# A change to a kernel

A Trainium2 kernel in Tile. Each change is traced through the code before it is run; then its result is given, and at the end why.

## The inputs

From the reference program:

~~~python
D_MODEL = 1024
BATCH = 1
SEQ = 1024
DEPTH = 1
DEC_BATCH = 8
DEC_SEQ = 1
PAST_LEN = 8192
PAGE_SIZE = 128
D_INNER_M = 2 * D_MODEL
P_M = 64
H_M = D_INNER_M // P_M
G_M = 4
HG_M = H_M // G_M
N_M = 128
CONV_M = D_INNER_M + 2 * G_M * N_M
H_G = 8
DK = 128
DV = 128
CONV_G = 2 * H_G * DK + H_G * DV
CONV_K = 4
CHUNK = 64
D_FF = ((8 * D_MODEL // 3 + 255) // 256) * 256
PLE_DIM = 256
DT_MIN = 0.001
DT_MAX = 0.1
EPS = 1e-6
IN_SIZES = (D_INNER_M, CONV_M, H_M, CONV_G, H_G * DV, H_G, H_G, 2 * D_MODEL)
N_IN = sum(IN_SIZES)
kernel_name = "hybrid_ssd_gdn_gated_merge_step"
_drawn_inputs = setup_inputs
def setup_inputs(seed: int = 0) -> dict:
    key = jax.random.key(seed)
    ks = iter(jax.random.split(key, 48))
    f32 = jnp.float32
    def nrm(shape, scale):
        return jax.random.normal(next(ks), shape, f32) * scale
    def gain(shape):
        return 1.0 + nrm(shape, 0.02)
    def dt_bias(shape):
        u = jax.random.uniform(next(ks), shape, f32)
        dt = jnp.exp(u * (math.log(DT_MAX) - math.log(DT_MIN)) + math.log(DT_MIN))
        return dt + jnp.log(-jnp.expm1(-dt))
    def a_log(shape):
        return jnp.log(jax.random.uniform(next(ks), shape, f32, 1.0, 16.0))
    L = DEPTH
    return {
        "x_prompt": nrm((BATCH, SEQ, D_MODEL), 1.0),
        "x_sample": nrm((DEC_BATCH, DEC_SEQ, D_MODEL), 1.0),
        "p_prompt": nrm((DEPTH, BATCH, SEQ, PLE_DIM), 1.0),
        "p_sample": nrm((DEPTH, DEC_BATCH, DEC_SEQ, PLE_DIM), 1.0),
        "state_ssm": nrm((DEPTH, DEC_BATCH, H_M, P_M, N_M), 0.1),
        "state_ssm_conv": nrm((DEPTH, DEC_BATCH, CONV_K - 1, CONV_M), 1.0),
        "state_gdn": nrm((DEPTH, DEC_BATCH, H_G, DK, DV), 0.1),
        "state_gdn_conv": nrm((DEPTH, DEC_BATCH, CONV_K - 1, CONV_G), 1.0),
        "norm_mix": gain((L, D_MODEL)),
        "w_in": nrm((L, D_MODEL, N_IN), D_MODEL ** -0.5),
        "ssm_conv_w": nrm((L, CONV_K, CONV_M), CONV_K ** -0.5),
        "ssm_conv_b": nrm((L, CONV_M), 0.01),
        "ssm_dt_bias": dt_bias((L, H_M)),
        "ssm_a_log": a_log((L, H_M)),
        "ssm_d": 1.0 + nrm((L, H_M), 0.1),
        "ssm_norm": gain((L, D_INNER_M)),
        "gdn_conv_w": nrm((L, CONV_K, CONV_G), CONV_K ** -0.5),
        "gdn_dt_bias": dt_bias((L, H_G)),
        "gdn_a_log": a_log((L, H_G)),
        "gdn_norm": gain((L, DV)),
        "w_branch_ssm": nrm((L, D_INNER_M, D_MODEL), D_INNER_M ** -0.5),
        "w_branch_gdn": nrm((L, H_G * DV, D_MODEL), (H_G * DV) ** -0.5),
        "w_out": nrm((L, D_MODEL, D_MODEL), D_MODEL ** -0.5),
        "norm_ffn": gain((L, D_MODEL)),
        "w_ffn_in": nrm((L, D_MODEL, 2 * D_FF), D_MODEL ** -0.5),
        "w_ffn_out": nrm((L, D_FF, D_MODEL), D_FF ** -0.5),
        "norm_pl": gain((L, D_MODEL)),
        "w_pl_gate": nrm((L, D_MODEL, D_MODEL), D_MODEL ** -0.5),
        "w_pl_proj": nrm((L, PLE_DIM, D_MODEL), PLE_DIM ** -0.5),
        "norm_final": gain((D_MODEL,)),
    }
def setup_inputs(seed=0):
    import zlib
    import numpy as np
    out = dict(_drawn_inputs(seed))
    spreads = {}
    factors = {'ssm_conv_b': 3.012,
     'ssm_norm': 5.667,
     'gdn_norm': 8.0,
     'norm_ffn': 4.778,
     'norm_pl': 8.0,
     'norm_final': 2.919}
    for name, (base, spread) in spreads.items():
        noise = np.random.default_rng([zlib.crc32(name.encode()), seed]).standard_normal(out[name].shape)
        drawn = base * np.exp(spread * noise) if base else spread * noise
        out[name] = __import__('jax').numpy.asarray(drawn.astype(out[name].dtype))
    for name, factor in factors.items():
        out[name] = (out[name] * factor).astype(out[name].dtype)
    return out
~~~

## The kernel

This version passes the check below. Parts that the changes do not touch are left out, as marked.

~~~python
from contextlib import ExitStack
import concourse.bass as bass
import concourse.tile as tile
from concourse import mybir
from concourse._compat import with_exitstack
from concourse.masks import make_identity
F32 = mybir.dt.float32
F32R = mybir.dt.float32r
AF = mybir.ActivationFunctionType
ALU = mybir.AluOpType
AX = mybir.AxisListType
PSUM = bass.MemoryType.PSUM
DRAM = bass.MemoryType.DRAM
P = 128
D = 1024
KD = 8
NP = 1024
NB = 8
NT = NP + NB
CHUNKS = ((0, 344), (344, 344), (688, 344))
C = 128
NC = NP // C
EPS = 1e-6
COL_Z, COL_X, COL_B, COL_C = 0, 2048, 4096, 4608
COL_DT, COL_Q, COL_K, COL_V = 5120, 5152, 6176, 7200
COL_G, COL_BETA, COL_A, COL_M = 8224, 9248, 9256, 9264
DFF = 2816
NF = DFF // P
R_B, R_A, NR = 32, 64, 72
NM0 = 2
RAWW = 3 + NP + 4 * NB
CONVN = RAWW - 3
# ... lines 33 to 41 left out
):
    nc = tc.nc
    V, S, G, TE = nc.vector, nc.scalar, nc.gpsimd, nc.tensor
    dma = nc.sync.dma_start
    w_in, w_branch_ssm, w_branch_gdn, w_out = w_in[0], w_branch_ssm[0], w_branch_gdn[0], w_out[0]
    w_ffn_in, w_ffn_out, w_pl_gate, w_pl_proj = w_ffn_in[0], w_ffn_out[0], w_pl_gate[0], w_pl_proj[0]
    cp = ctx.enter_context(tc.tile_pool(name="cp", bufs=1, reuse_waits="tile"))
    wp = ctx.enter_context(tc.tile_pool(name="wp", bufs=2, reuse_waits="tile"))
    slab = ctx.enter_context(tc.tile_pool(name="slab", bufs=1, reuse_waits="tile"))
    dr = ctx.enter_context(tc.tile_pool(name="dr", bufs=1, space=DRAM))
    pd = ctx.enter_context(tc.tile_pool(name="pd", bufs=3, space=PSUM))
    pt = ctx.enter_context(tc.tile_pool(name="pt", bufs=2, space=PSUM))
    py = ctx.enter_context(tc.tile_pool(name="py", bufs=2, space=PSUM))
    pz = ctx.enter_context(tc.tile_pool(name="pz", bufs=1, space=PSUM))
    def bc(ap, axis, shape):
        return ap.unsqueeze(axis).to_broadcast(shape)
    def mm(o, l, r, start=True, stop=True):
        TE.matmul(o, l, r, start=start, stop=stop)
    ident = cp.tile([P, P], F32, name="ident")
    make_identity(nc, ident)
    ones = cp.tile([P, P], F32, name="ones")
    G.memset(ones, 1.0)
    m40 = cp.tile([40, NB], F32, name="m40")
# ... lines 65 to 67 left out
    oneh = cp.tile([P, NC, NC], F32, name="oneh")
# ... lines 69 to 71 left out
    def bias_col(v, name):
        t = cp.tile([P, 1], F32, name=name)
        G.memset(t, v)
        return t
    b_eps = bias_col(EPS, "b_eps")
    b_epsq = bias_col(128.0 * EPS, "b_epsq")
    gcols = cp.tile([P, 41], F32, name="gcols")
    cwm = cp.tile([P, 120], F32, name="cwm")
    cwg = cp.tile([P, 96], F32, name="cwg")
    G_MIX, G_FFN, G_PL, G_SSM, G_GDN = 0, 8, 16, 24, 40
    def const_cols(pool):
        r0 = pool.tile([41, P], F32, name="r0")
        for src, o, n in ((norm_mix, 0, 8), (norm_ffn, 8, 8), (norm_pl, 16, 8), (ssm_norm, 24, 16), (gdn_norm, 40, 1)):
            dma(r0[o : o + n, :], src[0].rearrange("(k p) -> k p", p=P))
        r1 = pool.tile([120, P], F32, name="r1")
# ... lines 87 to 89 left out
        r2 = pool.tile([96, P], F32, name="r2")
        for j in range(4):
            dma(r2[24 * j : 24 * j + 24, :], gdn_conv_w[0][j].rearrange("(k p) -> k p", p=P))
        for r, dst, n in ((r0, gcols, 41), (r1, cwm, 120), (r2, cwg, 96)):
            t = pt.tile([P, 512], F32, name="pt")
            TE.transpose(t[:, :n], r, ident[:n, :n])
            V.tensor_copy(dst, t[:, :n])
    def gain(base, k):
        return gcols[:, base + k : base + k + 1]
    def split_raw(raw, nk):
        parts = []
        for k0 in range(0, nk, 4):
            n = min(4, nk - k0)
            wh = wp.tile([P, 4, P], F32R, name="wh", bufs=3)
            wl = wp.tile([P, 4, P], F32R, name="wl", bufs=3)
            S.copy(wh[:, :n], raw[:, k0 : k0 + n])
            V.tensor_tensor(wl[:, :n], raw[:, k0 : k0 + n], wh[:, :n].bitcast(F32), ALU.subtract)
            parts += [(wh[:, k], wl[:, k]) for k in range(n)]
        return parts
    def load_w(src, nk):
        with tc.high_priority(offset=2000):
            raw = wp.tile([P, 8, P], F32, name="wraw")
            dma(raw[:, :nk], src.rearrange("(k p) f -> p k f", p=P))
            return split_raw(raw, nk)
    def dense(wt, acts, evac):
        n = len(acts)
        for t0, tn in CHUNKS:
            ps = pd.tile([P, 512], F32, name="pd")
            o = ps[:, :tn]
            for i, (ah, al) in enumerate(acts):
                wh, wl = wt[i]
                h = ah[:, t0 : t0 + tn]
                mm(o, wh, h, i == 0, False)
                mm(o, wh, al[:, t0 : t0 + tn], False, False)
                mm(o, wl, h, False, i == n - 1)
            evac(t0, tn, o)
    def hilo(h, l, src):
        S.copy(h, src)
        V.tensor_tensor(l, src, h.bitcast(F32), ALU.subtract)
    def half_slabs(name):
        hs = [slab.tile([P, 2, 4, NT], F32R, name=f"{name}{i}", tag=f"sA{i}") for i in range(2)]
        return [(hs[k // 4][:, 0, k % 4], hs[k // 4][:, 1, k % 4]) for k in range(KD)], hs
    hacts, hs = half_slabs("h")
    wsm = wp.tile([P, 8, P], F32, name="wraw")
    G.memset(wsm, 0.0)
    with (
        tc.tile_pool(name="p0", bufs=1, side="right", reuse_waits="tile") as p0,
        tc.tile_pool(name="p0x", bufs=4, side="right", reuse_waits="tile") as p0x,
    ):
        gmix_bc = p0.tile([P, D], F32, name="gmix_bc")
        for tt in range(9):
            n = P if tt < 8 else NB
            xt = p0x.tile([P, D], F32, name="xt", bufs=9)
# ... lines 143 to 148 left out
            sq = p0x.tile([P, D], F32, name="sq")
            ss = p0x.tile([P, 1], F32, name="ss", bufs=9)
            S.activation(sq[:n], xt[:n], AF.Square, accum_out=ss[:n])
            sd = p0x.tile([P, 1], F32, name="sd", bufs=9)
            S.activation(sd[:n], ss[:n], AF.Sqrt, bias=b_eps[:n], scale=1.0 / D)
            rs = p0x.tile([P, 1], F32, name="rs", bufs=9)
            V.reciprocal(rs[:n], sd[:n])
            xn = p0x.tile([P, D], F32, name="xn")
            V.scalar_tensor_tensor(xn[:n], xt[:n], rs[:n], gmix_bc[:n], ALU.mult, ALU.mult)
            for q in range(2):
                t = pt.tile([P, 512], F32, name="pt")
# ... lines 160 to 169 left out
    acum_d = dr.tile([NR, NP], F32, name="acum_d")
    ea_d = dr.tile([NR, NP], F32, name="ea_d")
    rk_d = dr.tile([8, 16, P], F32, name="rk_d")
    rn_d = dr.tile([12, NC, P], F32, name="rn_d")
    small_d = dr.tile([4, NR * 8], F32, name="small_d")
    ktok_d = dr.tile([8, P, NC, P], F32, name="ktok_d")
    qg_d = dr.tile([8, P, NC, P], F32, name="qg_d")
    qk_d = dr.tile([8, P, NC, P], F32, name="qk_d")
    at_d = dr.tile([8, P, NC, P], F32, name="at_d")
    e_d = dr.tile([8, 4, NC, 32, 32], F32, name="e_d")
    dd_d = dr.tile([8, 4, NC, 32, 32], F32, name="dd_d")
    y_d = dr.tile([16, P, NP], F32, name="y_d")
    og_d = dr.tile([8, P, NP], F32, name="og_d")
    sg_d = dr.tile([16, P, NT], F32, name="sg_d")
    gate_d = dr.tile([8, P, NT], F32, name="gate_d")
    vb_d = dr.tile([8, P, NC, P], F32, name="vb_d")
    bcd_d = dr.tile([2, 4, NB, P], F32, name="bcd_d")
    stA = ExitStack()
    ca_ = stA.enter_context(tc.tile_pool(name="ca_", bufs=1, reuse_waits="tile"))
    colB = ca_.tile([P, NC, NR], F32, name="colB")
    colQ = ca_.tile([P, NC, NR], F32, name="colQ")
    ncolA = ca_.tile([P, NC, NR], F32, name="ncolA")
    rkc = ca_.tile([P, 8, NC], F32, name="rkc")
    colKB = ca_.tile([P, NC, 8], F32, name="colKB")
    clast = ca_.tile([P, NR, 8], F32, name="clast")
    decg = ca_.tile([P, 8, 8], F32, name="decg")
    dcol = ca_.tile([P, 16], F32, name="dcol")
    egc = ca_.tile([40, 8], F32, name="egc")
    negc = ca_.tile([40, 8], F32, name="negc")
    betac = ca_.tile([8, 8], F32, name="betac")
    dtp = ca_.tile([P, 16, NB], F32, name="dtp")
    dcp = ca_.tile([P, 16, NB], F32, name="dcp")
    xdec = ca_.tile([P, 16, NB], F32, name="xdec")
    zdec = ca_.tile([P, 16, NB], F32, name="zdec")
    bdec = ca_.tile([P, 4, NB], F32, name="bdec")
    cdec = ca_.tile([P, 4, NB], F32, name="cdec")
    kqdec = ca_.tile([P, 8, 2, NB], F32, name="kqdec")
    vdec = ca_.tile([P, 8, NB], F32, name="vdec")
    fkb = ca_.tile([P, NC, 8], F32, name="fkb")
    fkg = ca_.tile([P, NC, 8], F32, name="fkg")
    ydec = cp.tile([P, 16, NB], F32, name="ydec")
    odec = cp.tile([P, 8, NB], F32, name="odec")
    pA = ExitStack()
    mgp = pA.enter_context(tc.tile_pool(name="mgp", bufs=2, reuse_waits="tile"))
    def raw_proj(col, dst):
        t = mgp.tile([P, NT], F32, name="mg")
        dense(load_w(w_in[:, col : col + P], 8), hacts, lambda t0, tn, o: S.copy(t[:, t0 : t0 + tn], o))
        dma(dst, t)
    def mgate(j):
        raw_proj(COL_M + j * P, sg_d[j])
    with tc.tile_pool(name="pr", bufs=1, side="right", reuse_waits="tile") as pr:
        bias = pr.tile([NR, 1], F32, name="rbias")
        acol = pr.tile([NR, 1], F32, name="racol")
# ... lines 223 to 230 left out
        colA = pr.tile([P, NC, NR], F32, name="colA")
        decb = pr.tile([P, NR, 8], F32, name="decb")
        x1 = pr.tile([NR, NT], F32, name="x1")
        def ev(t0, tn, o):
            S.activation(x1[:, t0 : t0 + tn], o[:NR], AF.Identity, bias=bias)
# ... lines 236 to 238 left out
        beta = pr.tile([NR, NT], F32, name="beta")
        S.activation(beta[R_B : R_B + 8], x1[R_B : R_B + 8], AF.Sigmoid)
        ta = pr.tile([NR, NT], F32, name="ta")
        tb = pr.tile([NR, NT], F32, name="tb")
        td = pr.tile([NR, NT], F32, name="td")
        V.scalar_tensor_tensor(ta, x1, -1.0, x1, ALU.mult, ALU.max)
        S.activation(ta, ta, AF.Exp, scale=-1.0)
# ... lines 246 to 254 left out
        dtb = pr.tile([NR, NT], F32, name="dtb")
# ... lines 256 to 259 left out
        acum = pr.tile([NR, NC, C], F32, name="acum")
        one72 = pr.tile([NR, C], F32, name="one72")
# ... lines 262 to 271 left out
        sm = pr.tile([NR, 3, 8], F32, name="sm")
# ... lines 273 to 279 left out
        dtb_bc = pr.tile([P, NR, 8], F32, name="dtb_bc")
        dma(dtb_bc.rearrange("p r c -> p (r c)"), small_d[2].partition_broadcast(P))
        V.tensor_copy(decg, decb[:, R_A:NR])
        d_bc = pr.tile([P, 32], F32, name="d_bc")
# ... lines 284 to 289 left out
        for src, dst in ((acum, colA), (dtb, colB), (q1, colQ)):
            for q in range(2):
                t = pt.tile([P, 512], F32, name="pt")
# ... lines 293 to 301 left out
        s40 = pr.tile([NR, 2, 40], F32, name="s40")
# ... lines 303 to 306 left out
        t = pt.tile([P, 512], F32, name="pt")
# ... lines 308 to 313 left out
    hist_g = pC.enter_context(tc.tile_pool(name="hist_g", bufs=1, reuse_waits="tile"))
    conv = pC.enter_context(tc.tile_pool(name="conv", bufs=2, reuse_waits="tile"))
    class Branch:
        def __init__(self, hist, name, state, cw, has_bias, out_p, out_s):
            self.cw, self.bias, self.out_p, self.out_s = cw, has_bias, out_p, out_s
            self.name = name
            self.h = hist.tile([P, 24, 24], F32, name="h_" + name)
            self.tail = hist.tile([P, 24, 27], F32, name="t_" + name)
            src = state[0].rearrange("b j c -> (b j) c")
            for q in range(6):
                st = conv.tile([24, 512], F32, name="cst")
                dma(st, src[:, q * 512 : q * 512 + 512])
                t = pt.tile([P, 512], F32, name="pt")
# ... lines 327 to 329 left out
        def proj(self, t, col, out, dec):
            raw = conv.tile([P, RAWW], F32, name="raw")
# ... lines 332 to 334 left out
            def ev(t0, tn, o):
                n = min(tn, NP - t0)
                S.copy(raw[:, 3 + t0 : 3 + t0 + n], o[:, :n])
                if n < tn:
                    S.copy(rd[:, :, 3], o[:, n:])
# ... lines 340 to 342 left out
            ca = conv.tile([P, CONVN], F32, name="ca", bufs=1)
# ... lines 344 to 352 left out
        def states(self, pool):
            for q in range(6):
                t = pt.tile([P, 512], F32, name="pt")
                for k in range(4):
                    TE.transpose(t[:27, k * P : k * P + P], self.tail[:, 4 * q + k], ident)
                st = pool.tile([27, 512], F32, name="cso", tag="cst")
                S.copy(st, t[:27])
                cs = slice(q * 512, q * 512 + 512)
                dma(self.out_p[0, 0, :, cs], st[0:3])
                dma(self.out_s[0].rearrange("b j c -> (b j) c")[:, cs], st[3:])
    gdnc = Branch(hist_g, "g", state_gdn_conv, cwg, False, o_gdnc_p, o_gdnc_s)
    def gate_proj(col, out, dec, func):
        def ev(t0, tn, o):
            n = min(tn, NP - t0)
            S.activation(out[:, t0 : t0 + n], o[:, :n], func)
            if n < tn:
                S.activation(dec, o[:, n:], func)
        dense(load_w(w_in[:, col : col + P], 8), hacts, ev)
    with (
        tc.tile_pool(name="gk2", bufs=2, reuse_waits="tile") as g2,
        tc.tile_pool(name="gk1", bufs=1, reuse_waits="tile") as g1,
    ):
        def gdn_keys(h):
            kq = g2.tile([P, 2, NP], F32, name="kq")
            gdnc.proj(8 + h, COL_K + h * P, kq[:, 0], kqdec[:, h, 0])
            gdnc.proj(h, COL_Q + h * P, kq[:, 1], kqdec[:, h, 1])
            ss = g2.tile([P, 2, NC], F32, name="ss")
            for i in range(2):
                for q in range(2):
                    c4 = slice(4 * q, 4 * q + 4)
                    t = pt.tile([P, 512], F32, name="pt")
# ... lines 384 to 387 left out
                    if i == 0:
                        ktok = g2.tile([P, 4, P], F32, name="ktok")
                        S.copy(ktok, tv)
                        dma(ktok_d[h, :, c4], ktok)
                    sq = g2.tile([P, 4, P], F32, name="sq")
                    S.activation(sq, tv, AF.Square)
                    V.tensor_reduce(ss[:, i, c4], sq, AX.X, ALU.add)
            v = g1.tile([P, NP], F32, name="vt")
            gdnc.proj(16 + h, COL_V + h * P, v, vdec[:, h])
            for q in range(2):
                c4 = slice(4 * q, 4 * q + 4)
                t = pt.tile([P, 512], F32, name="pt")
# ... lines 400 to 402 left out
                vb = g2.tile([P, 4, P], F32, name="vb")
# ... lines 404 to 411 left out
            cols = g2.tile([P, 2, NC], F32, name="cols")
            V.scalar_tensor_tensor(cols[:, 0], ss[:, 0], -1.0, colB[:, :, R_B + h], ALU.mult, ALU.mult)
            V.tensor_copy(cols[:, 1], ss[:, 1])
            t = pt.tile([P, 512], F32, name="pt")
            TE.transpose(t[:16, :P], cols.rearrange("p i c -> p (i c)"), ident)
            rr = g2.tile([16, P], F32, name="rr")
            V.tensor_copy(rr, t[:16, :P])
            dma(rk_d[h], rr)
            bb = g1.tile([P, 2, NC, C], F32, name="bb")
            dma(bb.rearrange("p i c l -> p (i c l)"), rk_d[h].rearrange("r l -> (r l)").partition_broadcast(P))
            gb = g2.tile([P, NC, C], F32, name="gb")
            dma(gb.rearrange("p c l -> p (c l)"), acum_d[R_A + h].partition_broadcast(P))
            qg = g2.tile([P, NC, C], F32, name="qg")
# ... lines 425 to 438 left out
            at = g2.tile([P, NC, 2, C], F32, name="at")
            for q in range(4):
                t = py.tile([P, 512], F32, name="py")
# ... lines 442 to 453 left out
        def solve(b4):
            blk = g1.tile([P, 32, 32], F32, name="blk")
# ... lines 456 to 462 left out
            xs = g1.tile([P, 32, 32], F32, name="xs")
            tmp = g1.tile([P, 31, 31], F32, name="stmp")
# ... lines 465 to 484 left out
    with (
        tc.tile_pool(name="sa", bufs=2, reuse_waits="tile") as sa,
        tc.tile_pool(name="sw", bufs=2, reuse_waits="tile") as sw,
        tc.tile_pool(name="s1", bufs=1, reuse_waits="tile") as s1,
    ):
        def ssm_conv_group(g):
            Bt = sa.tile([P, NP], F32, name="Bt")
            ssmc.proj(16 + g, COL_B + g * P, Bt, bdec[:, g])
            Ct = sa.tile([P, NP], F32, name="Ct")
            ssmc.proj(20 + g, COL_C + g * P, Ct, cdec[:, g])
            X = []
            for i in range(4):
                xt = sa.tile([P, NP], F32, name="Xt", bufs=6)
                ssmc.proj(4 * g + i, COL_X + (4 * g + i) * P, xt, xdec[:, 4 * g + i])
                X.append(xt)
            return Bt, Ct, X
        def ssd(g, Bt, Ct, X):
            st = None
            h0 = 8 * g
            for c in range(NC):
                cs = slice(c * C, c * C + C)
                ab = sw.tile([P, 8, C], F32, name="ab")
# ... lines 507 to 512 left out
                t = pt.tile([P, 512], F32, name="pt")
# ... lines 514 to 516 left out
                xdt = sw.tile([P, 8, 64], F32, name="xdt")
                V.tensor_tensor(xdt, tv, bc(colB[:, c, h0 : h0 + 8], 2, [P, 8, 64]), ALU.mult)
                xdd = sw.tile([P, 8, 64], F32, name="xdd")
                G.tensor_tensor(xdd, xdt, bc(colQ[:, c, h0 : h0 + 8], 2, [P, 8, 64]), ALU.mult)
                t = pt.tile([P, 512], F32, name="pt")
                mm(t[:, 0:C], Bt[:, cs], Ct[:, cs])
                TE.transpose(t[:, C : 2 * C], Bt[:, cs], ident)
                bt = sw.tile([P, C], F32, name="btok")
                S.copy(bt, t[:, C : 2 * C])
                V.tensor_tensor(ab, ab, bc(t[:, 0:C], 1, [P, 8, C]), ALU.mult)
                yd = py.tile([P, 512], F32, name="py")
# ... lines 528 to 530 left out
                if c > 0:
                    yo = py.tile([P, 512], F32, name="py")
                    for i in range(4):
                        mm(yo[:, i * C : i * C + C], st[:, i * P : i * P + P], Ct[:, cs])
                    eb = sw.tile([P, 4, C], F32, name="eb")
# ... lines 536 to 538 left out
                ps = pz.tile([P, 512], F32, name="pz")
                mm(ps, bt, xdd.rearrange("p h q -> p (h q)"))
                sn = sw.tile([P, 512], F32, name="st", bufs=3)
# ... lines 542 to 557 left out
            t = pt.tile([P, 512], F32, name="pt")
            for i in range(4):
                TE.transpose(t[:, i * P : i * P + P], st[:, i * P : i * P + P], ident)
            so = s1.tile([P, 4, P], F32, name="so")
            S.copy(so.rearrange("p i n -> p (i n)"), t)
            dma(o_ssm_p[0, 0, h0 : h0 + 8].rearrange("(i a) q n -> (a q) i n", a=2), so)
        def ssm_gate(g, X):
            sqs = s1.tile([P, NP], F32, name="sqs")
            for i in range(4):
                z = sa.tile([P, NP], F32, name="zt")
# ... lines 568 to 574 left out
            t = pt.tile([P, 512], F32, name="pt")
            for c in range(NC):
                mm(t[:NC, :P], oneh[:, c], sqs[:, c * C : c * C + C], c == 0, c == NC - 1)
            rr = s1.tile([NC, P], F32, name="srr")
# ... lines 579 to 581 left out
            rb = s1.tile([P, NP], F32, name="srb")
# ... lines 583 to 598 left out
    sx = ctx.enter_context(tc.tile_pool(name="sx", bufs=1, side="right", reuse_waits="tile"))
    acc = sx.tile([P, KD, NT], F32, name="acc")
    with (
        tc.tile_pool(name="gr2", bufs=2, reuse_waits="tile") as r2,
        tc.tile_pool(name="gr1", bufs=1, reuse_waits="tile") as r1,
    ):
        EB = [r1.tile([P, 4, P], F32, name=f"EB{i}") for i in range(3)]
        DB = [r1.tile([P, 4, P], F32, name=f"DB{i}") for i in range(2)]
# ... lines 607 to 609 left out
        def quad(t):
            return t.rearrange("p (h d) -> p h d", h=4)
        def unit(b4, c):
            hs = slice(4 * b4, 4 * b4 + 4)
            eb, db = EB[(2 * c + b4) % 3], DB[b4]
            def load(src, name):
                t = r2.tile([P, 4, P], F32, name=name, bufs=3 if name == "kg" else 2)
                dma(t, src[hs, :, c].rearrange("h p l -> p h l"))
                return t
# ... lines 619 to 625 left out
            kbg = r1.tile([P, 4, P], F32, name="kbg")
            G.tensor_tensor(kbg, kg, bc(fkb[:, c, hs], 2, [P, 4, P]), ALU.mult)
            G.tensor_tensor(kg, kg, bc(fkg[:, c, hs], 2, [P, 4, P]), ALU.mult)
            t = quad(pt.tile([P, 512], F32, name="pt"))
            for h in range(4):
                mm(t[:, h], at[:, h], db[:, h])
            mt = r1.tile([P, 4, P], F32, name="mt")
            S.copy(mt, t)
            U = r2.tile([P, 4, P], F32, name="U", bufs=3)
            for it in range(3):
                src = eb if it == 0 else U
                t = quad(pt.tile([P, 512], F32, name="pt"))
# ... lines 638 to 640 left out
            t = quad(pt.tile([P, 512], F32, name="pt"))
            for h in range(4):
                mm(t[:, h], kbg[:, h], U[:, h])
            wT = r2.tile([P, 4, P], F32, name="wT")
            S.mul(wT, t, -1.0)
            s = state[b4]
            vp = quad(py.tile([P, 512], F32, name="py"))
# ... lines 648 to 651 left out
            vn = r2.tile([P, 4, P], F32, name="vn")
            S.copy(vn, vp)
            up = quad(py.tile([P, 512], F32, name="py"))
            for h in range(4):
                mm(up[:, h], kg[:, h], vn[:, h])
            s2 = r2.tile([P, 4, P], F32, name="gs", bufs=4)
# ... lines 658 to 663 left out
            po = quad(pz.tile([P, 512], F32, name="pz"))
# ... lines 665 to 668 left out
            on = r2.tile([P, 4, P], F32, name="on")
            S.activation(on, po, AF.Square)
            so = r2.tile([P, 4], F32, name="oss")
# ... lines 672 to 675 left out
            t = quad(pt.tile([P, 512], F32, name="pt"))
# ... lines 677 to 682 left out
        def norm_small(t, n, group, scale):
            sq = r1.tile([P, n, NB], F32, name=f"dsq{n}")
            V.tensor_tensor(sq, t, t, ALU.mult)
            ps = pt.tile([P, 512], F32, name="pt")
            mm(ps[:, : n * NB], ones, sq.rearrange("p t b -> p (t b)"))
            rs = r1.tile([P, n // group, NB], F32, name=f"drs{n}")
            if group == 1:
                S.activation(
                    rs, ps[:, : n * NB].rearrange("p (t b) -> p t b", b=NB), AF.Sqrt, bias=b_eps, scale=scale
                )
            else:
                V.tensor_reduce(
                    rs, ps[:, : n * NB].rearrange("p (g t b) -> p g b t", t=group, b=NB), AX.X, ALU.add
                )
                S.activation(rs, rs, AF.Sqrt, bias=b_eps, scale=scale)
            V.reciprocal(rs, rs)
            return rs
        xdtd = r1.tile([P, 16, NB], F32, name="xdtd")
        V.tensor_tensor(xdtd, xdec, dtp, ALU.mult)
        for i, src in enumerate((bdec, cdec)):
            t = pt.tile([P, 512], F32, name="pt")
            for g in range(4):
                TE.transpose(t[:NB, g * P : g * P + P], src[:, g], ident)
            btd = r2.tile([NB, 4, P], F32, name="btd", tag="sdt")
# ... lines 707 to 709 left out
        def ssm_dec(i):
            g, half, pair = i // 8, (i // 4) % 2, 4 * (i // 8) + i % 4
            bs = slice(4 * half, 4 * half + 4)
            if i % 4 == 0:
                for j in range(2):
                    bcs[j] = r1.tile([P, 4, P], F32, name=f"bc{j}")
                    dma(bcs[j], bcd_d[j, g, bs].partition_broadcast(P))
            hp = slice(2 * pair, 2 * pair + 2)
            s = r2.tile([P, 4, P], F32, name="sd", bufs=3)
            dma(s, state_ssm[0, bs, hp].rearrange("b a q n -> (a q) b n"))
            G.tensor_tensor(s, s, bc(dcp[:, pair, bs], 2, [P, 4, P]), ALU.mult)
            for b in range(4):
                bb = 4 * half + b
                V.scalar_tensor_tensor(
                    s[:, b], bcs[0][:, b], xdtd[:, pair, bb : bb + 1], s[:, b], ALU.mult, ALU.add
                )
            dma(o_ssm_s[0, bs, hp].rearrange("b a q n -> (a q) b n"), s)
            t = r2.tile([P, 4, P], F32, name="sdt")
            G.tensor_tensor(t, s, bcs[1], ALU.mult)
            V.tensor_reduce(ydec[:, pair, bs], t, AX.X, ALU.add)
        def ssm_dec_end():
            t = r1.tile([P, 16, NB], F32, name="ydt")
            V.tensor_tensor(t, xdec, bc(dcol, 2, [P, 16, NB]), ALU.mult)
            V.tensor_tensor(ydec, ydec, t, ALU.add)
            V.tensor_tensor(ydec, ydec, zdec, ALU.mult)
            rs = norm_small(ydec, 16, 4, 1.0 / 512)
            yv = ydec.rearrange("p (g t) b -> p g t b", t=4)
            V.tensor_tensor(yv, yv, bc(rs, 2, [P, 4, 4, NB]), ALU.mult)
            V.tensor_tensor(ydec, ydec, bc(gcols[:, G_SSM : G_SSM + 16], 2, [P, 16, NB]), ALU.mult)
        def gdn_dec(h):
            kqd = kqdec[:, h]
            rs = norm_small(kqd, 2, 1, 1.0)
            V.tensor_scalar(rs[:, 1], rs[:, 1], 128.0 ** -0.5, None, ALU.mult)
            V.tensor_tensor(kqd, kqd, rs, ALU.mult)
            kq40 = r1.tile([P, 40], F32, name="kq40")
            V.memset(kq40, 0.0)
            V.tensor_copy(kq40[:, 0:8], kqd[:, 0])
            V.tensor_copy(kq40[:, 32:40], kqd[:, 1])
            qkp = r1.tile([P, NB], F32, name="qkp")
            V.tensor_tensor(qkp, kqd[:, 0], kqd[:, 1], ALU.mult)
            t = pt.tile([P, 512], F32, name="pt")
            TE.transpose(t[:NB, 0:P], kqd[:, 0], ident)
            TE.transpose(t[:NB, P : 2 * P], vdec[:, h], ident)
            mm(t[:NB, 2 * P : 2 * P + 1], qkp, ones[:, 0:1])
            kv = r1.tile([NB, 2, P], F32, name="kvd")
            V.tensor_copy(kv.rearrange("b i d -> b (i d)"), t[:NB, : 2 * P])
            col = r1.tile([40, 1], F32, name="col40")
            V.tensor_copy(col, egc[:, h : h + 1])
            V.tensor_copy(col[0:8], t[:NB, 2 * P : 2 * P + 1])
            x40 = r1.tile([40, 3, P], F32, name="x40")
            ss = []
            for q in range(2):
                s = r2.tile([P, 4, P], F32, name="sd", bufs=3)
                ss.append(s)
                dma(s, state_gdn[0, 4 * q : 4 * q + 4, h].rearrange("b d e -> d b e"))
                t = py.tile([P, 512], F32, name="py")
                mm(t[:40], kq40, s)
                tmp = r2.tile([40, 4, P], F32, name="sdt")
                V.tensor_tensor(
                    tmp, t[:40].rearrange("p (b e) -> p b e", b=4), bc(m40[:, 4 * q : 4 * q + 4], 2, [40, 4, P]),
                    ALU.mult,
                )
                V.tensor_reduce(x40[:, q], tmp.rearrange("p b e -> p e b"), AX.X, ALU.add)
            xv = x40[:, 2]
            V.tensor_tensor(xv, x40[:, 0], x40[:, 1], ALU.add)
            V.scalar_tensor_tensor(xv[0:8], xv[0:8], negc[0:8, h : h + 1], kv[:, 1], ALU.mult, ALU.add)
            V.tensor_scalar(xv[0:8], xv[0:8], betac[:, h : h + 1], None, ALU.mult)
            cf = r1.tile([40, NB], F32, name="cf")
            V.tensor_scalar(cf, m40, col, None, ALU.mult)
            t = pt.tile([P, 512], F32, name="pt")
            mm(t[:, :NB], xv, cf)
            V.tensor_copy(odec[:, h], t[:, :NB])
            for q in range(2):
                s = ss[q]
                bs = slice(4 * q, 4 * q + 4)
                vbd = r2.tile([NB, 4, P], F32, name="sdt")
                V.tensor_tensor(
                    vbd, bc(xv[0:8], 1, [NB, 4, P]), bc(ident[:NB, bs], 2, [NB, 4, P]), ALU.mult
                )
                G.tensor_tensor(s, s, bc(decg[:, h, bs], 2, [P, 4, P]), ALU.mult)
                t = py.tile([P, 512], F32, name="py")
                mm(t, kv[:, 0], vbd)
                V.tensor_tensor(s, s, t.rearrange("p (b e) -> p b e", b=4), ALU.add)
                dma(o_gdn_s[0, bs, h].rearrange("b d e -> d b e"), s)
        def gdn_dec_end():
            rs = norm_small(odec, 8, 1, 1.0 / 128)
            V.tensor_tensor(odec, odec, rs, ALU.mult)
            V.tensor_scalar(odec, odec, gain(G_GDN, 0), None, ALU.mult)
        def load_split(dst, src, dec, k):
            t = mgp.tile([P, NT], F32, name="mg")
            dma(t[:, :NP], src)
            G.tensor_copy(t[:, NP:], dec)
            hilo(dst[:, 0, k], dst[:, 1, k], t)
        def ssm_branch(q):
            yq = slab.tile([P, 2, 4, NT], F32R, name=f"y{q}", tag=f"sA{q % 2}")
            for k in range(4):
                load_split(yq, y_d[4 * q + k], ydec[:, 4 * q + k], k)
            acts = [(yq[:, 0, k], yq[:, 1, k]) for k in range(4)]
            for f in range(8):
                def ev(t0, tn, o):
                    a = acc[:, f, t0 : t0 + tn]
                    if q == 0:
                        S.copy(a, o)
                    else:
                        V.tensor_tensor(a, a, o, ALU.add)
                dense(load_w(w_branch_ssm[512 * q : 512 * q + 512, f * P : f * P + P], 4), acts, ev)
        for c in range(NC):
# ... lines 817 to 826 left out
            else:
                ssm_branch(c - 4)
                gdn_dec(2 * c - 8)
                gdn_dec(2 * c - 7)
# ... lines 831 to 833 left out
    def sum_bc(sq, n, dst_fn):
        for t0 in range(0, n, 512):
            tn = min(512, n - t0)
            t = pt.tile([P, 512], F32, name="pt")
            mm(t[:, :tn], ones, sq[:, t0 : t0 + tn])
            dst_fn(t0, tn, t[:, :tn])
    def gain_split(dst, src, g):
        h, l = dst
        S.activation(h, src, AF.Copy, scale=g)
        V.scalar_tensor_tensor(l, src, g, h.bitcast(F32), ALU.mult, ALU.subtract)
    nrm = ctx.enter_context(tc.tile_pool(name="nrm", bufs=1, reuse_waits="tile"))
    slb = ctx.enter_context(tc.tile_pool(name="slb", bufs=8, reuse_waits="tile"))
    sbB = ExitStack()
    b2 = sbB.enter_context(tc.tile_pool(name="b2", bufs=2, reuse_waits="tile"))
    oacts, _ = half_slabs("o")
    for k in range(8):
        t = b2.tile([P, NT], F32, name="lt")
        dma(t[:, :NP], og_d[k])
        G.tensor_copy(t[:, NP:], odec[:, k])
        gt = b2.tile([P, NT], F32, name="sg")
        dma(gt, gate_d[k])
        S.activation(gt, gt, AF.Silu)
        V.tensor_tensor(t, t, gt, ALU.mult)
        hilo(*oacts[k], t)
    def part_tile(name, dt=F32R):
        return slb.tile([P, 2, NT], dt, name=name, tag="parts")
    macts = []
    x2 = acc
    for f in range(8):
        sm_ = b2.tile([P, NT], F32, name="lt")
# ... lines 864 to 866 left out
        sg = b2.tile([P, NT], F32, name="sg")
        dma(sg, sg_d[8 + f])
        S.activation(sg, sg, AF.Sigmoid)
        def ev(t0, tn, o):
            V.tensor_tensor(sg[:, t0 : t0 + tn], sg[:, t0 : t0 + tn], o, ALU.mult)
        dense(load_w(w_branch_gdn[:, f * P : f * P + P], 8), oacts, ev)
# ... lines 873 to 876 left out
        xf = b2.tile([P, 9, P], F32, name="xf")
# ... lines 878 to 880 left out
        for q in range(3):
            t = pt.tile([P, 512], F32, name="pt")
# ... lines 883 to 887 left out
    h2acts, _ = half_slabs("h2")
    def sq_add(sqs, f, pool):
        if f == 0:
            S.activation(sqs, x2[:, f], AF.Square)
        else:
            sq = pool.tile([P, NT], F32, name="sqt", tag="lt")
            S.activation(sq, x2[:, f], AF.Square)
            G.tensor_tensor(sqs, sqs, sq, ALU.add)
    def rms_bc(rb, sqs):
        sum_bc(
            sqs, NT,
            lambda t0, tn, o: S.activation(rb[:, t0 : t0 + tn], o, AF.Sqrt, bias=b_eps, scale=1.0 / D),
        )
        V.reciprocal(rb, rb)
    rb = nrm.tile([P, NT], F32, name="rb")
    sqs = nrm.tile([P, NT], F32, name="sqs")
    for f in range(8):
        def ev(t0, tn, o):
            a = x2[:, f, t0 : t0 + tn]
            V.tensor_tensor(a, a, o, ALU.add)
# ... lines 908 to 912 left out
    GRP = 4
    groups = [list(range(i, min(i + GRP, NF))) for i in range(0, NF, GRP)]
    gacts = {}
    def ffn_in(gi):
        for i in groups[gi]:
            gt = b2.tile([P, NT], F32, name="sg")
            up = b2.tile([P, NT], F32, name="lt")
            for dst, col in ((gt, i * P), (up, DFF + i * P)):
                dense(
                    load_w(w_ffn_in[:, col : col + P], 8), hB,
                    lambda t0, tn, o: V.tensor_tensor(
                        dst[:, t0 : t0 + tn], rb[:, t0 : t0 + tn], o, ALU.mult
                    ),
                )
            S.activation(gt, gt, AF.Silu)
            V.tensor_tensor(gt, gt, up, ALU.mult)
            g_ = part_tile("gu")
            gacts[i] = (g_[:, 0], g_[:, 1])
            hilo(*gacts[i], gt)
    def ffn_out(gi, end=None):
        n = len(groups[gi])
        r0 = groups[gi][0] * P
        acts = [gacts[i] for i in groups[gi]]
        for f in range(8):
            def ev(t0, tn, o):
                a = x2[:, f, t0 : t0 + tn]
                V.tensor_tensor(a, a, o, ALU.add)
            dense(load_w(w_ffn_out[r0 : r0 + n * P, f * P : f * P + P], n), acts, ev)
            if end is not None:
                end(f)
    rb2 = nrm.tile([P, NT], F32, name="rb", tag="rb")
    sqs2 = nrm.tile([P, NT], F32, name="sqs", tag="sqs")
    ffn_in(0)
    for gi in range(1, len(groups)):
        ffn_in(gi)
        if gi == len(groups) - 1:
            pacts = []
            for k in range(2):
                t = part_tile("ple")
                pacts.append((t[:, 0], t[:, 1]))
            for tt in range(9):
                n = P if tt < 8 else NB
                pr_ = b2.tile([P, 256], F32, name="pr", tag="xf")
                dma(pr_[:n], p_prompt[0, 0, tt * P : tt * P + P, :] if tt < 8 else p_sample[0, :, 0, :])
                t = pt.tile([P, 512], F32, name="pt")
                for k in range(2):
                    TE.transpose(t[:, k * P : k * P + n], pr_[:n, k * P : k * P + P], ident[:n, :n])
                    ts = slice(tt * P, tt * P + n)
                    hilo(pacts[k][0][:, ts], pacts[k][1][:, ts], t[:, k * P : k * P + n])
        ffn_out(gi - 1)
    h3acts, _ = half_slabs("h3")
    def end(f):
        gain_split(h3acts[f], x2[:, f], gain(G_PL, f))
        sq_add(sqs2, f, b2)
    ffn_out(len(groups) - 1, end)
    pe = []
    for f in range(8):
        if f % 2 == 0:
            pt2 = part_tile("pe", F32)
        pe.append(pt2[:, f % 2])
        dense(
            load_w(w_pl_proj[:, f * P : f * P + P], 2), pacts,
            lambda t0, tn, o: S.copy(pe[f][:, t0 : t0 + tn], o),
        )
    rms_bc(rb2, sqs2)
    for f in range(8):
        gt = b2.tile([P, NT], F32, name="sg")
        dense(
            load_w(w_pl_gate[:, f * P : f * P + P], 8), h3acts,
            lambda t0, tn, o: V.tensor_tensor(gt[:, t0 : t0 + tn], rb2[:, t0 : t0 + tn], o, ALU.mult),
        )
        S.activation(gt, gt, AF.Sigmoid)
        V.tensor_tensor(gt, gt, pe[f], ALU.mult)
        V.tensor_tensor(x2[:, f], x2[:, f], gt, ALU.add)
    sbB.close()
    with tc.tile_pool(name="fin", bufs=2, reuse_waits="tile") as fp, tc.tile_pool(name="fin1", bufs=1, reuse_waits="tile") as f1:
        gf = f1.tile([P, D], F32, name="gf")
        dma(gf, norm_final.partition_broadcast(P))
        for tt in range(9):
            n = P if tt < 8 else NB
            xo = fp.tile([P, D], F32, name="xo")
            for q in range(2):
                t = pt.tile([P, 512], F32, name="pt")
                for k in range(4):
                    TE.transpose(t[:n, k * P : k * P + P], x2[:, 4 * q + k, tt * P : tt * P + n], ident)
                S.copy(xo[:n, q * 512 : q * 512 + 512], t[:n])
            sq = fp.tile([P, D], F32, name="fsq")
            ss = fp.tile([P, 1], F32, name="fss")
            S.activation(sq[:n], xo[:n], AF.Square, accum_out=ss[:n])
            S.activation(ss[:n], ss[:n], AF.Sqrt, bias=b_eps[:n], scale=1.0 / D)
            V.reciprocal(ss[:n], ss[:n])
            V.scalar_tensor_tensor(xo[:n], xo[:n], ss[:n], gf[:n], ALU.mult, ALU.mult)
            dma(y_prompt[0, tt * P : tt * P + P, :] if tt < 8 else y_sample[:, 0, :], xo[:n])
_INS = [
# ... lines 1007 to 1011 left out
_OUTS = [
# ... lines 1013 to 1018 left out
def kernel(**inputs):
# ... lines 1020 to 1026 left out
    for name in _INS:
        a = _np.ascontiguousarray(inputs[name])
        arrays[f"in_{name}_dram"] = a
        args.append(nc.dram_tensor(f"in_{name}_dram", a.shape, _mybir.dt.from_np(a.dtype), kind="ExternalInput").ap())
    for i, (shape, dtype) in enumerate(_OUTS):
        dt = _mybir.dt.from_np(_np.dtype(dtype))
        args.append(nc.dram_tensor(f"out_{i}_dram", shape, dt, kind="ExternalOutput").ap())
# ... lines 1034 to 1038 left out
~~~

## The check

Each version is built for the chip and then run in the instruction-level simulator with its race detector on. The run must end, and the outputs must be finite and agree with the reference within bounds. A version can fail by a data race, a semaphore race, a deadlock, NaN or inf, wrong values, a read of memory that it has not written, or a refusal by the build. The simulator fills memory that was never written with NaN and refuses most reads of bytes that still belong to an earlier tile. Tile gives a tile its slot at its first write; tiles of one tag take their slots in the order in which the code first writes them, while other ready work may be reordered; a deadlock over slots is found when the kernel is built.

## Change 1, to the kernel above

~~~diff
--- before.py
+++ after.py
@@ -111,9 +111,9 @@
             raw = wp.tile([P, 8, P], F32, name="wraw")
             dma(raw[:, :nk], src.rearrange("(k p) f -> p k f", p=P))
             return split_raw(raw, nk)
-    def dense(wt, acts, evac):
+    def dense(wt, acts, evac, chunks=CHUNKS):
         n = len(acts)
-        for t0, tn in CHUNKS:
+        for t0, tn in chunks:
             ps = pd.tile([P, 512], F32, name="pd")
             o = ps[:, :tn]
             for i, (ah, al) in enumerate(acts):
@@ -182,6 +182,7 @@
     og_d = dr.tile([8, P, NP], F32, name="og_d")
     sg_d = dr.tile([16, P, NT], F32, name="sg_d")
     gate_d = dr.tile([8, P, NT], F32, name="gate_d")
+    pe_d = dr.tile([8, P, NT], F32, name="pe_d")
     vb_d = dr.tile([8, P, NC, P], F32, name="vb_d")
     bcd_d = dr.tile([2, 4, NB, P], F32, name="bcd_d")
     stA = ExitStack()
@@ -598,6 +599,24 @@
     pC.close()
     sx = ctx.enter_context(tc.tile_pool(name="sx", bufs=1, side="right", reuse_waits="tile"))
     acc = sx.tile([P, KD, NT], F32, name="acc")
+    def load_split(pool, name, dst, src, dec, k):
+        t = pool.tile([P, NT], F32, name=name)
+        dma(t[:, :NP], src)
+        G.tensor_copy(t[:, NP:], dec)
+        hilo(dst[:, 0, k], dst[:, 1, k], t)
+    def ssm_branch(q, pool, name):
+        yq = slab.tile([P, 2, 4, NT], F32R, name=f"y{q}", tag=f"sA{q % 2}")
+        for k in range(4):
+            load_split(pool, name, yq, y_d[4 * q + k], ydec[:, 4 * q + k], k)
+        acts = [(yq[:, 0, k], yq[:, 1, k]) for k in range(4)]
+        for f in range(8):
+            def ev(t0, tn, o):
+                a = acc[:, f, t0 : t0 + tn]
+                if q == 0:
+                    S.copy(a, o)
+                else:
+                    V.tensor_tensor(a, a, o, ALU.add)
+            dense(load_w(w_branch_ssm[512 * q : 512 * q + 512, f * P : f * P + P], 4), acts, ev)
     with (
         tc.tile_pool(name="gr2", bufs=2, reuse_waits="tile") as r2,
         tc.tile_pool(name="gr1", bufs=1, reuse_waits="tile") as r1,
@@ -795,24 +814,6 @@
             rs = norm_small(odec, 8, 1, 1.0 / 128)
             V.tensor_tensor(odec, odec, rs, ALU.mult)
             V.tensor_scalar(odec, odec, gain(G_GDN, 0), None, ALU.mult)
-        def load_split(dst, src, dec, k):
-            t = mgp.tile([P, NT], F32, name="mg")
-            dma(t[:, :NP], src)
-            G.tensor_copy(t[:, NP:], dec)
-            hilo(dst[:, 0, k], dst[:, 1, k], t)
-        def ssm_branch(q):
-            yq = slab.tile([P, 2, 4, NT], F32R, name=f"y{q}", tag=f"sA{q % 2}")
-            for k in range(4):
-                load_split(yq, y_d[4 * q + k], ydec[:, 4 * q + k], k)
-            acts = [(yq[:, 0, k], yq[:, 1, k]) for k in range(4)]
-            for f in range(8):
-                def ev(t0, tn, o):
-                    a = acc[:, f, t0 : t0 + tn]
-                    if q == 0:
-                        S.copy(a, o)
-                    else:
-                        V.tensor_tensor(a, a, o, ALU.add)
-                dense(load_w(w_branch_ssm[512 * q : 512 * q + 512, f * P : f * P + P], 4), acts, ev)
         for c in range(NC):
             unit(0, c)
             unit(1, c)
@@ -824,13 +825,54 @@
                     ssm_dec(8 * c + i)
                 if c == 3:
                     ssm_dec_end()
-            else:
-                ssm_branch(c - 4)
-                gdn_dec(2 * c - 8)
-                gdn_dec(2 * c - 7)
+            elif c < 7:
+                for h in range(3 * c - 12, min(3 * c - 9, 8)):
+                    gdn_dec(h)
+                ssm_branch(c - 4, mgp, "mg")
         gdn_dec_end()
     pA.close()
     stA.close()
+    nrm = ctx.enter_context(tc.tile_pool(name="nrm", bufs=1, reuse_waits="tile"))
+    slb = ctx.enter_context(tc.tile_pool(name="slb", bufs=8, reuse_waits="tile"))
+    b2 = ctx.enter_context(tc.tile_pool(name="b2", bufs=2, reuse_waits="tile"))
+    def part_tile(name, dt=F32R):
+        return slb.tile([P, 2, NT], dt, name=name, tag="parts")
+    def load_o(dst, k):
+        t = b2.tile([P, NT], F32, name="lt")
+        dma(t[:, :NP], og_d[k])
+        G.tensor_copy(t[:, NP:], odec[:, k])
+        gt = b2.tile([P, NT], F32, name="sg")
+        dma(gt, gate_d[k])
+        S.activation(gt, gt, AF.Silu)
+        V.tensor_tensor(t, t, gt, ALU.mult)
+        hilo(dst[:, 0, k % 4], dst[:, 1, k % 4], t)
+    ssm_branch(3, b2, "lt")
+    os_ = []
+    for q in range(2):
+        os_.append(slab.tile([P, 2, 4, NT], F32R, name=f"o{q}", tag=f"sA{q}"))
+        for k in range(4):
+            load_o(os_[q], 4 * q + k)
+    oacts = [(os_[k // 4][:, 0, k % 4], os_[k // 4][:, 1, k % 4]) for k in range(8)]
+    pacts = []
+    for k in range(2):
+        t = part_tile("ple")
+        pacts.append((t[:, 0], t[:, 1]))
+    for tt in range(9):
+        n = P if tt < 8 else NB
+        pr_ = b2.tile([P, 256], F32, name="pr", tag="xf")
+        dma(pr_[:n], p_prompt[0, 0, tt * P : tt * P + P, :] if tt < 8 else p_sample[0, :, 0, :])
+        t = pt.tile([P, 512], F32, name="pt")
+        for k in range(2):
+            TE.transpose(t[:, k * P : k * P + n], pr_[:n, k * P : k * P + P], ident[:n, :n])
+            ts = slice(tt * P, tt * P + n)
+            hilo(pacts[k][0][:, ts], pacts[k][1][:, ts], t[:, k * P : k * P + n])
+    for f in range(8):
+        pe_ = b2.tile([P, NT], F32, name="pe", tag="xf")
+        dense(
+            load_w(w_pl_proj[:, f * P : f * P + P], 2), pacts,
+            lambda t0, tn, o: S.copy(pe_[:, t0 : t0 + tn], o),
+        )
+        dma(pe_d[f], pe_)
     def sum_bc(sq, n, dst_fn):
         for t0 in range(0, n, 512):
             tn = min(512, n - t0)
@@ -841,22 +883,6 @@
         h, l = dst
         S.activation(h, src, AF.Copy, scale=g)
         V.scalar_tensor_tensor(l, src, g, h.bitcast(F32), ALU.mult, ALU.subtract)
-    nrm = ctx.enter_context(tc.tile_pool(name="nrm", bufs=1, reuse_waits="tile"))
-    slb = ctx.enter_context(tc.tile_pool(name="slb", bufs=8, reuse_waits="tile"))
-    sbB = ExitStack()
-    b2 = sbB.enter_context(tc.tile_pool(name="b2", bufs=2, reuse_waits="tile"))
-    oacts, _ = half_slabs("o")
-    for k in range(8):
-        t = b2.tile([P, NT], F32, name="lt")
-        dma(t[:, :NP], og_d[k])
-        G.tensor_copy(t[:, NP:], odec[:, k])
-        gt = b2.tile([P, NT], F32, name="sg")
-        dma(gt, gate_d[k])
-        S.activation(gt, gt, AF.Silu)
-        V.tensor_tensor(t, t, gt, ALU.mult)
-        hilo(*oacts[k], t)
-    def part_tile(name, dt=F32R):
-        return slb.tile([P, 2, NT], dt, name=name, tag="parts")
     macts = []
     x2 = acc
     for f in range(8):
@@ -945,64 +971,59 @@
     ffn_in(0)
     for gi in range(1, len(groups)):
         ffn_in(gi)
-        if gi == len(groups) - 1:
-            pacts = []
-            for k in range(2):
-                t = part_tile("ple")
-                pacts.append((t[:, 0], t[:, 1]))
-            for tt in range(9):
-                n = P if tt < 8 else NB
-                pr_ = b2.tile([P, 256], F32, name="pr", tag="xf")
-                dma(pr_[:n], p_prompt[0, 0, tt * P : tt * P + P, :] if tt < 8 else p_sample[0, :, 0, :])
-                t = pt.tile([P, 512], F32, name="pt")
-                for k in range(2):
-                    TE.transpose(t[:, k * P : k * P + n], pr_[:n, k * P : k * P + P], ident[:n, :n])
-                    ts = slice(tt * P, tt * P + n)
-                    hilo(pacts[k][0][:, ts], pacts[k][1][:, ts], t[:, k * P : k * P + n])
         ffn_out(gi - 1)
     h3acts, _ = half_slabs("h3")
     def end(f):
         gain_split(h3acts[f], x2[:, f], gain(G_PL, f))
         sq_add(sqs2, f, b2)
     ffn_out(len(groups) - 1, end)
-    pe = []
-    for f in range(8):
-        if f % 2 == 0:
-            pt2 = part_tile("pe", F32)
-        pe.append(pt2[:, f % 2])
-        dense(
-            load_w(w_pl_proj[:, f * P : f * P + P], 2), pacts,
-            lambda t0, tn, o: S.copy(pe[f][:, t0 : t0 + tn], o),
-        )
     rms_bc(rb2, sqs2)
-    for f in range(8):
-        gt = b2.tile([P, NT], F32, name="sg")
-        dense(
-            load_w(w_pl_gate[:, f * P : f * P + P], 8), h3acts,
-            lambda t0, tn, o: V.tensor_tensor(gt[:, t0 : t0 + tn], rb2[:, t0 : t0 + tn], o, ALU.mult),
-        )
-        S.activation(gt, gt, AF.Sigmoid)
-        V.tensor_tensor(gt, gt, pe[f], ALU.mult)
-        V.tensor_tensor(x2[:, f], x2[:, f], gt, ALU.add)
-    sbB.close()
-    with tc.tile_pool(name="fin", bufs=2, reuse_waits="tile") as fp, tc.tile_pool(name="fin1", bufs=1, reuse_waits="tile") as f1:
-        gf = f1.tile([P, D], F32, name="gf")
-        dma(gf, norm_final.partition_broadcast(P))
-        for tt in range(9):
-            n = P if tt < 8 else NB
-            xo = fp.tile([P, D], F32, name="xo")
-            for q in range(2):
-                t = pt.tile([P, 512], F32, name="pt")
-                for k in range(4):
-                    TE.transpose(t[:n, k * P : k * P + P], x2[:, 4 * q + k, tt * P : tt * P + n], ident)
-                S.copy(xo[:n, q * 512 : q * 512 + 512], t[:n])
-            sq = fp.tile([P, D], F32, name="fsq")
-            ss = fp.tile([P, 1], F32, name="fss")
-            S.activation(sq[:n], xo[:n], AF.Square, accum_out=ss[:n])
-            S.activation(ss[:n], ss[:n], AF.Sqrt, bias=b_eps[:n], scale=1.0 / D)
-            V.reciprocal(ss[:n], ss[:n])
-            V.scalar_tensor_tensor(xo[:n], xo[:n], ss[:n], gf[:n], ALU.mult, ALU.mult)
-            dma(y_prompt[0, tt * P : tt * P + P, :] if tt < 8 else y_sample[:, 0, :], xo[:n])
+    gws = []
+    finp = ctx.enter_context(tc.tile_pool(name="fin", bufs=1, reuse_waits="tile"))
+    gf = finp.tile([P, D], F32, name="gf")
+    dma(gf, norm_final.partition_broadcast(P))
+    def gate_add(f, t0, tn, o):
+        ts = slice(t0, t0 + tn)
+        gt = b2.tile([P, 384], F32, name="pg", tag="sg")
+        V.tensor_tensor(gt[:, :tn], rb2[:, ts], o, ALU.mult)
+        S.activation(gt[:, :tn], gt[:, :tn], AF.Sigmoid)
+        pe_ = b2.tile([P, 384], F32, name="pe2", tag="xf")
+        dma(pe_[:, :tn], pe_d[f, :, ts])
+        V.tensor_tensor(gt[:, :tn], gt[:, :tn], pe_[:, :tn], ALU.mult)
+        V.tensor_tensor(x2[:, f, ts], x2[:, f, ts], gt[:, :tn], ALU.add)
+    def final(tt):
+        n = P if tt < 8 else NB
+        ts = slice(tt * P, tt * P + n)
+        ss = finp.tile([P, 3], F32, name="fss", bufs=3)
+        xo = finp.tile([P, D], F32, name="xo", bufs=2)
+        halves = []
+        for q in range(2):
+            t = pt.tile([P, 512], F32, name="pt") if q == 0 else py.tile([P, 512], F32, name="py")
+            halves.append(t)
+            for k in range(4):
+                TE.transpose(t[:n, k * P : k * P + P], x2[:, 4 * q + k, ts], ident)
+            sq = b2.tile([P, 512], F32, name="fsq", tag="lt")
+            S.activation(sq[:n], t[:n], AF.Square, accum_out=ss[:n, q : q + 1])
+        V.tensor_tensor(ss[:n, 2:3], ss[:n, 0:1], ss[:n, 1:2], ALU.add)
+        S.activation(ss[:n, 2:3], ss[:n, 2:3], AF.Sqrt, bias=b_eps[:n], scale=1.0 / D)
+        V.reciprocal(ss[:n, 2:3], ss[:n, 2:3])
+        for q in range(2):
+            c = slice(512 * q, 512 * q + 512)
+            V.scalar_tensor_tensor(xo[:n, c], halves[q][:n], ss[:n, 2:3], gf[:n, c], ALU.mult, ALU.mult)
+        dma(y_prompt[0, ts, :] if tt < 8 else y_sample[:, 0, :], xo[:n])
+    for part in (((0, 384), (384, 384)), ((768, 264),)):
+        for f in range(8):
+            if len(gws) == f:
+                w = slb.tile([P, 2, 8, P], F32R, name="gw", tag="parts")
+                with tc.high_priority(offset=2000):
+                    raw = wp.tile([P, 8, P], F32, name="wraw")
+                    dma(raw, w_pl_gate[:, f * P : f * P + P].rearrange("(k p) f -> p k f", p=P))
+                    S.copy(w[:, 0], raw)
+                    V.tensor_tensor(w[:, 1], raw, w[:, 0].bitcast(F32), ALU.subtract)
+                gws.append([(w[:, 0, k], w[:, 1, k]) for k in range(8)])
+            dense(gws[f], h3acts, lambda t0, tn, o: gate_add(f, t0, tn, o), part)
+        for tt in range(6) if len(part) == 2 else range(6, 9):
+            final(tt)
 _INS = [
     "x_prompt", "x_sample", "p_prompt", "p_sample", "state_ssm", "state_ssm_conv", "state_gdn", "state_gdn_conv",
     "norm_mix", "w_in", "ssm_conv_w", "ssm_conv_b", "ssm_dt_bias", "ssm_a_log", "ssm_d", "ssm_norm",
~~~

### Trace

1. The hunks, in order.
- `dense` gains `chunks=CHUNKS`; it uses tag `pd`, 3 banks.
- `pe_d`, a DRAM tile [8, 128, 1032], is new.
- `load_split` and `ssm_branch` move ahead of pools `gr2`/`gr1` and take a pool and a tag name.
- The `c` loop runs three `gdn_dec` calls per trip for c = 4..6, and `ssm_branch(3)` leaves the loop.
- `nrm`, `slb` and `b2` open right after `stA.close()`. `b2` now sits on `ctx`, and `sbB` is gone.
- The `o` slabs, `pacts` and the `w_pl_proj` product are made earlier. The product goes through tag `xf` to `pe_d`.
- The old final block, with `sbB.close()` and pools `fin`/`fin1`, is replaced. Now there are `gws` in tag `parts`, pool `fin` (bufs=1: `gf`, `fss`×3, `xo`×2), `gate_add` and `final`.

2. Chunks. Part one is (0,384) and (384,384), so it covers tokens 0..767. Part two is (768,264) and ends at 1032 = NT. `o = ps[:, :tn]` is at most 384 fp32 = 1536 B, inside one 2048 B bank. In `final`, tt = 0 reads columns 0..127, tt = 5 reads 640..767, tt = 8 reads 1024..1031. Each token group is finished by `gate_add` before its `final`, for all eight f. Coverage is exact.

3. Decode heads. `range(3 * c - 12, min(3 * c - 9, 8))` gives 0,1,2 at c = 4, then 3,4,5 at c = 5, and 6,7 at c = 6. All eight are done once. At c = 7 neither branch runs after the units. `gdn_dec_end()` follows, then `load_o` reads `odec`, which lives in `cp`. `ssm_branch` gets q = 0, 1, 2 in the loop and q = 3 after it. `ssm_dec_end` at c = 3 precedes all of them, and q == 0 is still the trip that copies into `acc`. No head or quarter is missed.

4. Does `ssm_branch(3, b2, "lt")` use a closed pool? It takes its temporary from `b2`, opened three lines above, and its slab from tag `sA1`, in `slab` on `ctx`. `mgp` is closed by then and is not named. Then `o0` takes `sA0`, last held by y2, and `o1` takes `sA1` after y3. Tile orders those reuses, since the last readers are matmuls already in the code.

5. Who writes `pe_d` before `dma(pe_[:, :tn], pe_d[f, :, ts])`? `dma(pe_d[f], pe_)` writes each row whole, from a `pe_` that three chunks (344 × 3 = 1032) fill. The tile is tracked like the other `dr` tiles, so write and read are ordered by Tile's dependency. The late-bound `pe_` in the lambda is called inside the same trip, so it names the right tile.

6. Tag `parts`, 8 slots. A `gw` tile is 2·8·128·4 = 8192 B against 2·1032·4 = 8256 B for `part_tile`, so the slot size stays at 8256. Can eight live `gw` tiles starve something? They are first written after every `gu` tile, whose last reader is `ffn_out`. The eighth `gw` takes the eighth slot and nothing later asks for that tag. In part two `len(gws)` is 8 and f stops at 7, so no new tile is made. No cycle of slots appears here.

7. Operands in `final`. `t[:n]` is filled over 512 columns by four transposes. `V.scalar_tensor_tensor` takes `halves[q][:n]` from PSUM and `gf`, `ss` from SBUF. That is one PSUM tensor input, as the Trainium skill's PSUM page requires of VectorE. `halves` holds one `pt` bank and one `py` bank per tt, out of two each. The three columns of `ss` are written before being read. These are legal and finite.

8. Space: the removed `sbB.close()` used to free `b2` before `fin` opened. Now `b2` and `fin` are open together. Bytes per partition at that point:
- `wp`: `wraw` 2·4096 + `wh` 3·2048 + `wl` 3·2048 = 20480.
- `slab`: two tags of 2·4·1032·4 = 33024, so 66048.
- `acc` on the right: 8·1032·4 = 33024.
- `nrm`: 2·4128 = 8256.
- `slb`: 8·8256 = 66048.
- `b2`: `lt` 2·4128 + `sg` 2·4128 + `xf` 2·(9·128·4 = 4608) = 25728.
- `cp`, from printed tiles only: 512 + 512 + 32 + 256 + 4 + 4 + 164 + 480 + 384 + 512 + 256 = 3116.

9. The sum without `fin` is 20480 + 66048 + 33024 + 8256 + 66048 + 25728 + 3116 = 222700. The Trainium skill's SBUF page gives 224 KiB = 229376 B active per partition, and about 208 KiB = 212992 B with the descriptor scratch reserved. The earlier version already holds these same pools together during the FFN, at 222700 B, and builds. So its limit must lie above 212992, and the scratch is evidently smaller or absent in this build. The physical 229376 is still the ceiling, which leaves at most 6676 B.

10. `fin` adds `gf` 4096 + `xo` 2·4096 = 8192 + `fss` 3·12 = 36, that is 12324 B. The total is 222700 + 12324 = 235024 B, 5648 B above 229376 before any padding or unprinted `cp` tile. Does anything shrink to make room? `fsq`, `pg` and `pe2` reuse `b2` tags and add nothing. `gw` sits inside `slb`. No tile in `wp`, `slab`, `nrm` or `slb` got smaller, and none of these pools closes before the end. The earlier `fin`/`fin1` pair had 25728 B of `b2` freed beneath it. Here nothing is freed.

11. Could an earlier peak matter too? While `gr2`/`gr1` are open the diff adds no SBUF tile, so that peak is unchanged. The excess is confined to the tail.

12. Weighing. Coverage, slot order, DRAM ordering and operand rules all close. The deciding lines of `unit` are partly left out but unchanged. The one fault found is that `fin` is opened on top of a still-open `b2`, with a printed-lines minimum of 235024 B against 229376 B of physical partition. It does not depend on any schedule and is met during allocation, before simulation. The forecast is that the build finds no space.

Verdict before the run: the build refuses it (chance of passing: 5 in 100).

### Result

The version was refused by the build.

~~~text
ValueError: Not enough space for pool "fin" with 12.09375 kb per partition, max_allocated=0 in MemoryType.SB. There was 5.28125 kb per partition left
  Pool allocated at kernel.py:982
  line 1056, in kernel: hybrid_step(tc, *args)
~~~

## Trying a fix

Steps 8 to 10 found it: `fin` is opened above the still-open `b2`. The message's 12.09375 kb is `gf`, two `xo` and three `fss`, padded; 5.28125 kb is left. A repair must free 6.8125 kb; the two `xo` slots alone are 8 kb, and `xf` can hold them.

~~~diff
--- before.py
+++ after.py
@@ -996,5 +996,5 @@
         ts = slice(tt * P, tt * P + n)
         ss = finp.tile([P, 3], F32, name="fss", bufs=3)
-        xo = finp.tile([P, D], F32, name="xo", bufs=2)
+        xo = b2.tile([P, D], F32, name="xo", tag="xf")
         halves = []
         for q in range(2):
~~~

`fin` falls to 4096 B of `gf` and 96 B of padded `fss`, 4.09375 kb against 5.28125 kb. An `xo` needs 4096 B, and an `xf` slot has 4608 B, so `b2` does not grow. The new risk is slot order: `xo` shares two slots with `pe2`. Each is written, read and released inside its own call, so no cycle forms. What the refusal may have hidden, likely in the new tail, is the larger doubt. Chance of passing: 88 in 100.

The patched version passed the check.

The run confirms that `fin` now fits and that the whole program passes in the simulator; it was not run on a chip. The patch cures the fault and keeps two `xo` buffers. It gives up separate slots: part two's `pe2` loads must wait until earlier `xo` tiles are stored. By the message's figure and the smaller pool, 5408 - 4192 = 1216 B are left once `fin` is open.

## Why change 1 failed

The deciding rule is that pools open together must fit one partition. It comes from the message, as do the bytes left and the padded size of `fss`, 32 B a buffer; the bytes of `gf` and `xo` come from the code.

In the passing original, `sbB.close()` released 25728 B (`lt` 8256, `sg` 8256, `xf` 9216) before `fin` and `fin1` opened.

On a chip. The build refuses this version, so no program exists and nothing reaches a chip.

The trace in hindsight. The forecast was right, by the real cause; steps 8 to 10 decided it. Step 10's "`fss` 3·12 = 36, that is 12324 B" is false against the message: 96 B and 12384 B. Its excess of 5648 B was a floor, and the real shortfall is 6976 B. Step 4's "opened three lines above" is also false: `b2` is opened twelve lines above the call. Step 1's "three `gdn_dec` calls per trip for c = 4..6" is false at c = 6, where the range gives two, 6 and 7, as step 3 has it. The 6676 B in step 9 was stated as "at most", and 5408 B was left. The message supports its doubt about the scratch: 222700 + 5408 = 228108 B, above 212992 B. Step 8 used printed `cp` tiles only, and some `cp` lines are left out. The refusal did not test steps 2 to 7; the patched version's pass agrees with their conclusions.

To carry over. When a change opens or enlarges a pool, or keeps one open longer, add up in bytes per partition all the pools that are then open together, counting every buffer at its padded size.
